# A change to a kernel

A Trainium2 kernel in raw Bass. Each change is traced through the code before it is run; then its result is given, and at the end why.

## The inputs

From the reference program:

~~~python
D_MODEL = 1024
BATCH = 1
SEQ = 1024
DEPTH = 1
HEAD_DIM = 64
N_HEADS = D_MODEL // HEAD_DIM
N_HEADS_SB = N_HEADS // 2
N_HEADS_DIL = N_HEADS - N_HEADS_SB
D_SB = N_HEADS_SB * HEAD_DIM
D_DIL = N_HEADS_DIL * HEAD_DIM
D_IN = 3 * D_SB + 3 * D_DIL
D_FF = 2816
DILATED_PATTERNS = ((128, 1), (512, 4), (2048, 16))
BLOCK = 128
ROPE_THETA = 10000.0
RMS_EPS = 1e-6
HALF_STEP = 0.5
kernel_name = 'hybrid_stickbreak_dilated_macaron'
_drawn_inputs = setup_inputs
def setup_inputs(seed: int = 0) -> dict:
    key = jax.random.key(seed)
    ks = jax.random.split(key, 16)
    def normal(k, shape, scale):
        return jax.random.normal(k, shape, jnp.float32) * scale
    def gain(k, shape):
        return 1.0 + 0.02 * jax.random.normal(k, shape, jnp.float32)
    dm, df = D_MODEL ** -0.5, D_FF ** -0.5
    return {
        'x': normal(ks[0], (BATCH, SEQ, D_MODEL), 1.0),
        'ffn1_norm': gain(ks[1], (DEPTH, D_MODEL)),
        'ffn1_w_gate': normal(ks[2], (DEPTH, D_MODEL, D_FF), dm),
        'ffn1_w_up': normal(ks[3], (DEPTH, D_MODEL, D_FF), dm),
        'ffn1_w_down': normal(ks[4], (DEPTH, D_FF, D_MODEL), df),
        'mix_norm': gain(ks[5], (DEPTH, D_MODEL)),
        'w_in': normal(ks[6], (DEPTH, D_MODEL, D_IN), dm),
        'sb_out_norm': gain(ks[7], (DEPTH, D_SB)),
        'dil_out_norm': gain(ks[8], (DEPTH, D_DIL)),
        'w_out': normal(ks[9], (DEPTH, D_MODEL, D_MODEL), dm),
        'ffn2_norm': gain(ks[10], (DEPTH, D_MODEL)),
        'ffn2_w_gate': normal(ks[11], (DEPTH, D_MODEL, D_FF), dm),
        'ffn2_w_up': normal(ks[12], (DEPTH, D_MODEL, D_FF), dm),
        'ffn2_w_down': normal(ks[13], (DEPTH, D_FF, D_MODEL), df),
        'final_norm': gain(ks[14], (D_MODEL,)),
    }
def setup_inputs(seed=0):
    import zlib
    import numpy as np
    out = dict(_drawn_inputs(seed))
    spreads = {}
    factors = {'ffn1_norm': 5.052,
     'sb_out_norm': 5.703,
     'dil_out_norm': 5.956,
     'ffn2_norm': 8.0,
     'final_norm': 2.873}
    for name, (base, spread) in spreads.items():
        noise = np.random.default_rng([zlib.crc32(name.encode()), seed]).standard_normal(out[name].shape)
        drawn = base * np.exp(spread * noise) if base else spread * noise
        out[name] = jnp.asarray(drawn.astype(out[name].dtype))
    for name, factor in factors.items():
        out[name] = (out[name] * factor).astype(out[name].dtype)
    return out
~~~

## The kernel

This version passes the check below. Parts that the changes do not touch are left out, as marked.

~~~python
from contextlib import ExitStack
import numpy as np
import concourse.bass as bass
from concourse import mybir
F32 = mybir.dt.float32
F32R = mybir.dt.float32r
ALU = mybir.AluOpType
ACT = mybir.ActivationFunctionType
P = 128
SEQ = 1024
D = 1024
DFF = 2816
HEAD = 64
HALF = 512
TT = SEQ // P
KT = D // P
CH = 2
PAIRS = 4
GROUP = D // 2
EPS = 1e-6
SCALE = HEAD ** -0.5
# ... lines 22 to 53 left out
    def turn(self, pe, r, bank, read=0):
        b, half, f = self.b, r // 2, 4 * (r % 2)
# ... lines 56 to 65 left out
        half, f = r // 2, 4 * (r % 2)
# ... lines 67 to 71 left out
        half, f = r // 2, 4 * (r % 2)
# ... lines 73 to 79 left out
def address(eng, value):
    return value if isinstance(value, int) else eng.snap(value)
NP = DFF // (2 * P)
# ... lines 83 to 86 left out
RING = 8
# ... lines 88 to 93 left out
DOWN = ((H11, "w00", 0, True, (0, 0)), (H21, "w10", 4, True, (0, 0)), (HS2, T2_AT, 0, False, (0, 1)),
# ... lines 95 to 99 left out
def ffn_block(nc, b, sem, tag, weights, norm, next_norm, t, scratch, x_src, store, load_x=False, next_weights=None,
              final_gain=None):
    with ExitStack() as ctx:
# ... lines 103 to 114 left out
        rows = t.work[:, :].rearrange("p (t d) -> p t d", d=D)
# ... lines 116 to 157 left out
        TURNS_X = ((0, 0, 0), (0, 4, 4), (1, 4, 4), (1, 0, 4))
# ... lines 159 to 418 left out
        def _(dve):
# ... lines 420 to 511 left out
            for j in range(4):
                dve.scalar_tensor_tensor(out=x_raw[3][:, j, :], in0=b.ps[:, 4 + j, :],
                                         scalar=norm.gain[:, j:j + 1], in1=x_raw[2][:, j, :], op0=ALU.mult,
                                         op1=ALU.subtract).then_inc(x_sum, 1)
# ... lines 516 to 519 left out
            dve.tensor_tensor(x_raw[0], x_raw[2], x_raw[0], ALU.subtract).then_inc(x_sum, 1)
            weight_lo(6)
            weight_lo(7)
            for n in range(PRODUCTS_ALL):
# ... lines 524 to 528 left out
                if n == 2:
                    dve.wait_ge(x_sum, 9)
                    dve.tensor_tensor(x_raw[1], x_raw[1], x_raw[0], ALU.subtract).then_inc(x_sum, 1)
# ... lines 532 to 554 left out
        def _(pe):
            def turn(r):
                half, f, bank = TURNS_X[r]
# ... lines 558 to 561 left out
                for i in range(4):
                    pe.wait_ge(norm.scaled, 4 * half + i + 1)
                    for j in range(4):
                        last = pe.transpose(b.ps[:, bank + j, i * P:(i + 1) * P],
                                            b.scaled[:, i, (f + j) * P:(f + j + 1) * P], b.ident[:, :])
                        if i == 3:
                            last.then_inc(norm.turned, 1)
            def gate_up(n):
# ... lines 570 to 585 left out
                hi, lo = ring(True, n % RING), ring(False, n % RING)
# ... lines 587 to 593 left out
            def down(m):
                i, c = m // NP, m % NP
                _, _, bank, opens, _ = DOWN[i]
                hi, lo = b_op(True, m), b_op(False, m)
# ... lines 598 to 620 left out
            for m in range(STEPS_B):
# ... lines 622 to 625 left out
                    pe.wait_ge(y_added, 4 * 6)
                    next_norm.turn(pe, 0, 4)
# ... lines 628 to 650 stand in the diff
        s -= 1
        if s < 0:
# ... lines 653 to 663 stand in the diff
    if s == STEPS - 1 and project:
        return it + (kind + 1) // 2, (kind + 1) % 2, 0
    return None
# ... lines 667 to 692 stand in the diff
        w_loaded = [sem(f"w_loaded{i}") for i in range(2)]
        w_hi_done, w_split = sem("w_hi_done"), sem("w_split")
        proj_ready, proj_free = sem("proj_ready"), sem("proj_free")
        sb_hi_done = sem("sb_qk_hi_done")
        rot_swapped, rot_cos, rot_sin, rot_sum = (sem(f"rot_{n}") for n in ("swapped", "cos", "sin", "sum"))
        rot_hi_done, rot_split = sem("rot_hi_done"), sem("rot_split")
        z_ready = sem("z_ready")
        gates_ready, products_ready, sb_weights = sem("gates_ready"), sem("products_ready"), sem("sb_weights")
        dil_max, dil_negmax, dil_exp, dil_inv, dil_weights = (
            sem(f"dil_{n}") for n in ("max", "negmax", "exp", "inv", "weights"))
        scores_seen = sem("dil_scores_seen")
# ... lines 704 to 714 stand in the diff
            k = kind + ahead
            return it + k // 2, k % 2
        def run(it, kind):
            return 2 * it + kind
        @block.sync
        def _(sp):
            def load_weights(it, kind, piece):
                n = 3 * kind + piece
                slot = n % 2
                first = address(sp, (6 * it + n) * P)
                sp.wait_ge(w_split, 2 + 6 * it + n - 1)
                sp.dma_start(w_raw[slot][:, :, :], w_in[bass.ds(first, P), :].rearrange(
                    "p (k c) -> p k c", k=KT)).then_inc(w_loaded[slot], 16)
            def load_out_weights(f):
                sp.dma_start(b.w_raw[:, f % 2, :, :], w_out[f * P:(f + 1) * P, :].rearrange(
                    "p (k c) -> p k c", k=KT)).then_inc(out_w_loaded[f % 2], 16)
            def swap_halves(it, kind, j):
                sp.wait_ge(proj_free, 1 + HALVES * run(it, kind) + j + 1)
                for head in range(2):
                    for part in range(2):
                        src = head * HEAD + part * 32
# ... lines 736 to 747 stand in the diff
                if project:
                    load_weights(it1, kind1, V)
                if kind1 == DIL_KIND:
# ... lines 751 to 754 left out
                if kind1 == DIL_KIND:
                    swap_halves(it1, kind1, 2)
                    swap_halves(it1, kind1, 3)
                if not project:
# ... lines 759 to 796 stand in the diff
                                       ).then_inc(sb_weights, 1)
            def split_weights(it, kind, piece):
# ... lines 799 to 801 left out
                pool.tensor_tensor(w_lo[slot][:, :, :], w_raw[slot][:, :, :], w_hi[slot][:, :, :].bitcast(F32),
                                   ALU.subtract).then_inc(w_split, 1)
            def rotate_cos(it, j):
                half = PRODUCTS[j][1]
                n = ROTATED * it + j
                pool.wait_ge(proj_free, 1 + HALVES * run(it, DIL_KIND) + j + 1)
# ... lines 808 to 810 left out
            def step(it, kind, s, project=True, last=False):
                it1, kind1 = pair_of(it, kind, 1)
# ... lines 813 to 848 left out
        def _(act):
            def split_weights(it, kind, piece):
# ... lines 851 to 853 left out
                done = {Q: -2, K: 0, V: 3}[piece]
                if not (piece != V and isinstance(it, int) and run(it, kind) == 0):
# ... lines 856 to 871 stand in the diff
                act.activation(weight[s % 2][a][:, keys], weight[s % 2][a][:, keys], ACT.Exp, scale=SCALE,
                               bias=neg_max[:, c:c + 1], accum_out=row_sum[:, c:c + 1]).then_inc(dil_exp, 1)
# ... lines 874 to 878 left out
            def weights_hi(it, kind, s, j, v_turn):
                n = 1 + TURNS * run(it, kind) + turn_index(s, j, v_turn)
# ... lines 881 to 889 stand in the diff
                               b.ps[:, bank, :].rearrange("p (t h c) -> p t h c", h=2, c=HEAD), ACT.Copy
                               ).then_inc(turn_hi_done, 1)
            def projected(it, kind, j, bank=BANK_PROJ):
                piece, half = PRODUCTS[j]
                cols = slice(half * HALF, (half + 1) * HALF)
                act.wait_ge(proj_ready, 1 + HALVES * run(it, kind) + j + 1)
                if piece == V:
                    act.activation(v_turned[:, :], b.ps[:, bank, :], ACT.Copy).then_inc(proj_free, 1)
                elif kind == SB_KIND:
                    act.activation(qk_hi[kind][piece][:, cols], b.ps[:, bank, :], ACT.Copy
                                   ).then_inc(sb_hi_done, 1)
                else:
                    act.wait_ge(rot_split, 1 + ROTATED * it + j)
                    act.activation(rot_in[:, :], b.ps[:, bank, :], ACT.Copy).then_inc(proj_free, 1)
            def split_out_weights(f):
                if f == 0:
                    act.wait_ge(proj_ready, 1 + HALVES * 2 * PAIRS)
                act.wait_ge(out_w_loaded[f % 2], 16 * (f // 2 + 1))
                act.activation(norm.xn_hi[:, f, :], b.w_raw[:, f % 2, :, :].rearrange("p k c -> p (k c)"), ACT.Copy,
                               scale=group_gain[:, f:f + 1]).then_inc(out_w_hi_done, 1)
            def rotated_hi(it, j):
                piece, half = PRODUCTS[j]
                act.wait_ge(rot_sum, ROTATED * it + j + 1)
                act.activation(qk_hi[DIL_KIND][piece][:, half * HALF:(half + 1) * HALF], rot_out[:, :],
# ... lines 914 to 920 stand in the diff
                nit, nkind, ns = (it, kind, s + 1) if s < STEPS - 1 else (it1, kind1, 0)
                ahead = not (last and s == STEPS - 1)
                leads = nkind == SB_KIND
                if ahead and leads:
                    elementwise(nit, nkind, ns, 0)
# ... lines 926 to 942 stand in the diff
                if project and ENDS.get(s) == 2:
                    split_weights(it1, kind1, V)
                if more_after(it, project) and ENDS.get(s) == 3:
# ... lines 946 to 967 left out
            with act.Fori(0, PAIRS - 1) as it:
                one_run(it, SB_KIND, 2)
                one_run(it, DIL_KIND)
                one_run(it + 1, SB_KIND, 0, 2)
            one_run(PAIRS - 1, SB_KIND, 2)
            one_run(PAIRS - 1, DIL_KIND, project=False, last=True)
# ... lines 974 to 999 stand in the diff
                dve.wait_ge(dil_exp, n)
                dve.reciprocal(row_inv[:, c:c + 1], row_sum[:, c:c + 1]).then_inc(dil_inv, 1)
                dve.wait_ge(dil_inv, n)
                dve.tensor_scalar(weight[s % 2][a][:, keys], weight[s % 2][a][:, keys], row_inv[:, c:c + 1], None,
                                  ALU.mult).then_inc(dil_weights, 1)
# ... lines 1005 to 1008 left out
                    masked_max(it, s, a)
            def weights_lo(it, kind, s, j, v_turn):
# ... lines 1011 to 1019 stand in the diff
                dve.tensor_tensor(v_both[kind][:, part, :, HEAD:P],
                                  b.ps[:, bank, :].rearrange("p (t h c) -> p t h c", h=2, c=HEAD),
# ... lines 1022 to 1034 stand in the diff
                dve.wait_ge(sb_hi_done, ROTATED * it + j + 1)
                dve.tensor_tensor(qk_lo[SB_KIND][piece][:, cols], b.ps[:, bank, :],
                                  qk_hi[SB_KIND][piece][:, cols].bitcast(F32), ALU.subtract
                                  ).then_inc(proj_free, 1)
            def rotate(it, j):
                half = PRODUCTS[j][1]
                cols = slice(half * HALF, (half + 1) * HALF)
                n = ROTATED * it + j
                dve.wait_ge(rot_swapped, 64 * (n + 1))
                dve.tensor_tensor(rot_swap[:, :], rot_swap[:, :], sin_sb[:, cols], ALU.mult).then_inc(rot_sin, 1)
                dve.wait_ge(rot_sin, n + 1)
                dve.wait_ge(rot_cos, n + 1)
                dve.tensor_tensor(rot_out[:, :], rot_out[:, :], rot_swap[:, :], ALU.add).then_inc(rot_sum, 1)
            def rotated_lo(it, j):
                piece, half = PRODUCTS[j]
                cols = slice(half * HALF, (half + 1) * HALF)
                dve.wait_ge(rot_hi_done, ROTATED * it + j + 1)
# ... lines 1052 to 1054 left out
            def step(it, kind, s, project=True, last=False):
                it1, kind1 = pair_of(it, kind, 1)
                nit, nkind, ns = (it, kind, s + 1) if s < STEPS - 1 else (it1, kind1, 0)
                ahead = not (last and s == STEPS - 1)
                rot = None
                if project and kind1 == DIL_KIND and ENDS.get(s - 1, HALVES) < ROTATED:
                    rot = (it1, ENDS[s - 1])
                leads = nkind == DIL_KIND
                if ahead and leads:
                    elementwise(nit, nkind, ns, 0)
# ... lines 1065 to 1086 stand in the diff
            def one_run(it, kind, first=0, end=STEPS, project=True, last=False):
                for s in range(first, end):
                    step(it, kind, s, project, last)
            norm.lo_part(dve, 2, 0)
            for j in range(HALVES):
                if j < ROTATED:
                    projected_lo(0, j, first_bank(j))
                if j == 0:
                    norm.lo_part(dve, 3, 0)
# ... lines 1096 to 1103 stand in the diff
            ones.then_inc(tables_ready, 1)
            elementwise(0, SB_KIND, 0, 0)
            elementwise(0, SB_KIND, 0, 1)
# ... lines 1107 to 1114 left out
        def _(pe):
            def project(it, kind, u0, u1, bank=BANK_PROJ, ahead=0):
                for u in range(u0, u1):
                    j, k = u // KT, u % KT
                    piece, half = PRODUCTS[j]
                    n = 3 * kind + piece
                    hi, lo = w_hi[n % 2], w_lo[n % 2]
                    cols = slice(half * HALF, (half + 1) * HALF)
                    out = b.ps[:, bank, :]
                    if k == 0:
                        pe.wait_ge(w_split, 2 + 6 * it + n + 1)
                        if not (ahead and j == 0):
                            pe.wait_ge(proj_free, 1 + HALVES * run(it, kind) + j - ahead)
                    pe.matmul(out, hi[:, k, :], norm.xn_hi[:, k, cols], start=(k == 0), stop=False)
                    pe.matmul(out, hi[:, k, :], norm.xn_lo[:, k, cols], start=False, stop=False)
                    last = pe.matmul(out, lo[:, k, :], norm.xn_hi[:, k, cols], start=False, stop=(k == KT - 1))
# ... lines 1131 to 1183 stand in the diff
                if before is not None:
                    pe.wait_ge(turn_split, before)
                for t in range(4):
                    last = pe.transpose(b.ps[:, bank, t * P:(t + 1) * P], v_turned[:, t * P:(t + 1) * P],
# ... lines 1188 to 1204 stand in the diff
                if bank:
                    it0, kind0, s0, _ = bank
                    weighted_values(*bank, not (isinstance(it0, int) and it0 == PAIRS - 1 and kind0 == DIL_KIND))
            def step(it, kind, s, proj=True, last=False):
                it1, kind1 = pair_of(it, kind, 1)
                nit, nkind, ns = (it, kind, s + 1) if s < STEPS - 1 else (it1, kind1, 0)
                if not (last and s == STEPS - 1):
                    scores(nit, nkind, ns)
# ... lines 1213 to 1228 stand in the diff
            pe.sem_inc(proj_free, 1)
            pe.sem_inc(proj_ready, 1)
            pe.sem_inc(pv_ready, 4)
            pe.sem_inc(o_copied, 1)
            pe.sem_inc(rot_split, 1)
            pe.sem_inc(z_ready, 1)
            norm.turn(pe, 2, 0)
            for j in range(HALVES):
                if j == 2:
                    pe.wait_ge(norm.lo, 16)
# ... lines 1239 to 1250 left out
            one_run(PAIRS - 1, SB_KIND, 2)
            one_run(PAIRS - 1, DIL_KIND, proj=False, last=True)
# ... lines 1253 to 1269 stand in the diff
        def sb(name, shape, dt=F32):
            return ctx.enter_context(nc.sbuf_tensor(f"out_{name}", shape, dt))
# ... lines 1272 to 1277 left out
        x_loaded = [sem(f"out_x_loaded{t}") for t in range(TT // 2)]
# ... lines 1279 to 1288 left out
        COLS = 2 * OQ // P
        @block.sync
        def _(sp):
# ... lines 1292 to 1315 left out
        def _(pool):
            for n in range(2 * QUARTERS):
                first = n % 2 * (KT // 2)
                pool.wait_ge(o_squared, n + 1)
                pool.tensor_tensor(o_sq[:, first:first + 2, :], o_sq[:, first:first + 2, :],
                                   o_sq[:, first + 2:first + 4, :], ALU.add).then_inc(o_halved, 1)
# ... lines 1322 to 1325 left out
        def _(act):
# ... lines 1327 to 1337 left out
            def roots(q):
                act.wait_ge(sums_ready, q + 1)
                act.activation(root[:, q * COLS:(q + 1) * COLS], b.ps[:, BANK_SUM[q], 0:COLS], ACT.Sqrt,
                               scale=1.0 / GROUP, bias=b.eps[:, 0:1]).then_inc(root_done, 1)
# ... lines 1342 to 1351 left out
        def _(dve):
# ... lines 1353 to 1360 left out
            def reciprocals(q):
                cols = slice(q * COLS, (q + 1) * COLS)
                dve.wait_ge(root_done, q + 1)
                dve.reciprocal(rstd[:, cols], root[:, cols]).then_inc(rstd_done, 1)
# ... lines 1365 to 1368 left out
            for t in range(TT):
# ... lines 1370 to 1378 left out
                for half in range(2):
                    cols = slice(half * HALF, (half + 1) * HALF)
# ... lines 1381 to 1390 left out
        def _(pe):
# ... lines 1392 to 1401 left out
            for t in range(TT):
                tok = slice(t * P, (t + 1) * P)
                for half in range(2):
                    cols = slice(half * HALF, (half + 1) * HALF)
# ... lines 1406 to 1423 left out
    def __init__(self, sb, work=None):
        self.work = sb("work", [P, TT * D]) if work is None else work
        self.xr_hi, self.xr_lo = (sb(f"x_operands_{n}", [P, 3, 4, HALF], F32R) for n in ("hi", "lo"))
        self.wr_hi, self.wr_lo = (sb(f"w_ring_{n}", [P, 4, HALF], F32R) for n in ("hi", "lo"))
# ... lines 1428 to 1430 left out
def constants():
    half = HEAD // 2
    inv_freq = np.float32(10000.0) ** (-np.arange(half, dtype=np.float32) / np.float32(half))
    ang = (np.arange(SEQ, dtype=np.float32)[None, :] * inv_freq[:, None]).astype(np.float32).astype(np.float64)
    cos, sin = np.cos(ang).astype(np.float32), np.sin(ang).astype(np.float32)
    cos_rows = np.concatenate([cos] * 4)
# ... lines 1437 to 1448 stand in the diff
    with ExitStack() as ctx:
        def sem(name):
            return ctx.enter_context(nc.semaphore(name))
        def sb(name, shape, dt=F32):
            return ctx.enter_context(nc.sbuf_tensor(name, shape, dt))
        b = Buffers()
        b.ps = ctx.enter_context(nc.psum_tensor("banks", [P, 8, HALF], F32))
        b.ident = sb("ident_sb", [P, P])
# ... lines 1457 to 1462 left out
        b.first_pair = [sb(f"first_{n}", [P, KT, SEQ], F32R) for n in ("hi", "lo")]
# ... lines 1464 to 1467 left out
        mix_norm = Norm(sem, "mix_norm", b, gains[:, 1, :], *b.first_pair)
        ffn2_norm = Norm(sem, "ffn2_norm", b, gains[:, 3, :], None, None)
        final_norm = Norm(sem, "final_norm", b, None, None, None)
        scratch = (nc.dram_tensor("h_operands", [NP, P, 7, HALF], F32, kind="Internal").ap(),
                   nc.dram_tensor("down_operands", [NP, P, 2, 2, HALF], F32, kind="Internal").ap())
        with ExitStack() as first:
# ... lines 1474 to 1480 stand in the diff
            with (nc.sbuf_tensor("out_o_hi", [P, KT, SEQ], F32R) as o_hi,
                  nc.sbuf_tensor("out_o_lo", [P, KT, SEQ], F32R) as o_lo):
                output_block(nc, b, sem, b.first_pair, (o_hi, o_lo), o_dram, x_dram)
# ... lines 1484 to 1500 left out
        "mix_norm": feature_tiles(i["mix_norm"]),
# ... lines 1502 to 1518 left out
~~~

## The check

Each version is built for the chip and then run in the instruction-level simulator with its race detector on. The run must end, and the outputs must be finite and agree with the reference within bounds. A version can fail by a data race, a semaphore race, a deadlock, NaN or inf, wrong values, a read of memory that it has not written, or a refusal by the build. The simulator fills memory that was never written with NaN and refuses most reads of bytes that still belong to an earlier tile.

## Change 1, to the kernel above

~~~diff
--- before.py
+++ after.py
@@ -628,23 +628,28 @@
                 if next_weights is not None and m == 6 * NP + 8:
                     next_norm.turn(pe, 1, 4, 4)
 STEPS = 8
-QG = 256
 SB_KIND, DIL_KIND = 0, 1
 HALVES = 6
 Q, K, V = 0, 1, 2
 PRODUCTS = ((Q, 0), (K, 0), (Q, 1), (K, 1), (V, 0), (V, 1))
 ROTATED = 4
 ROTATE_BEHIND = 1
-UNITS = ((1, 3), (0, 2, 2), (1, 0, 4, 3), (0, 3, 3, 0, 2), (2, 6), (0, 2, 2), (0, 3, 1, 1), (0, 2, 2, 2, 1))
+UNITS = ((2, 2), (2, 2), (2, 4, 2), (3, 2, 3), (2, 1, 3, 2), (2, 1, 3, 2), (2, 1, 3, 1, 0), (0, 0, 1, 0, 0))
 ENDS = {next(s for s in range(STEPS) if sum(map(sum, UNITS[:s + 1])) >= KT * (j + 1)): j for j in range(HALVES)}
-TURNS = 22
+def ends_before(s, j):
+    return s in ENDS and units_between(s, j)[0] < KT * (ENDS[s] + 1) <= units_between(s, j)[1]
+def turned_tiles(s, j):
+    return [(a, k) for a in range(2) for k in range(s + 1)][4 * j:4 * j + 4]
+def banks_of(s):
+    return (s + 2) // 2
+def bank_count(s):
+    return sum(banks_of(u) for u in range(s))
+BANKS = bank_count(STEPS)
+TURNS = BANKS + 2
 def turn_index(s, j, v_turn):
-    return 1 + sum(u % 4 + 1 for u in range(s)) + j + (v_turn and s == STEPS - 1)
-def bank_count(s):
-    return sum(u % 4 + 1 for u in range(s))
-BANKS = bank_count(STEPS)
-def wt_part(s, j):
-    return 2 * ((bank_count(s) + j) % 4)
+    return 1 + bank_count(s) + j + (v_turn and s == STEPS - 1)
+def wt_slot(s, j):
+    return (bank_count(s) + j) % 4
 def banks_back(it, kind, s, j, n):
     while j < n:
         n -= j + 1
@@ -653,11 +658,11 @@
             if isinstance(it, int) and it == 0 and kind == 0:
                 return None
             it, kind, s = (it, 0, STEPS - 1) if kind == 1 else (it - 1, 1, STEPS - 1)
-        j = s % 4
+        j = banks_of(s) - 1
     return it, kind, s, j - n
 def values_done(it, kind, s, j):
     bank = banks_back(it, kind, s, j, 2)
-    return bank[:3] if bank and bank[3] == bank[2] % 4 else None
+    return bank[:3] if bank and bank[3] == banks_of(bank[2]) - 1 else None
 def v_turned_in(it, kind, s, project):
     if s == 0:
         return it, kind, 1
@@ -667,26 +672,25 @@
 def units_between(s, j):
     start = sum(map(sum, UNITS[:s])) + sum(UNITS[s][:j])
     return start, start + UNITS[s][j]
-def heads_block(nc, b, sem, norm, w_in, neg_mask, log_count, cos, sin, o_dram, w_out, group_gain):
+def heads_block(nc, b, sem, norm, w_in, mask, log_count, cos, sin, o_dram, w_out, group_gain):
     with ExitStack() as ctx:
         def sb(name, shape, dt=F32):
             return ctx.enter_context(nc.sbuf_tensor(f"heads_{name}", shape, dt))
         cos_sb, sin_sb = sb("cos", [P, SEQ]), sb("sin", [P, SEQ])
         log_count_sb = sb("log_count", [P, SEQ])
-        neg_f = sb("neg_f", [P, P])
-        wt_hi = sb("wt_hi", [P, TT, QG], F32R)
-        wt_lo = sb("wt_lo", [P, TT, QG], F32R)
-        o_stage = sb("o_stage", [P, SEQ])
+        mask_f = sb("mask_f", [P, 4, P])
+        wt = sb("wt", [P, 4, 4, 2, P], F32R)
+        o_stage = sb("o_stage", [HEAD, 2, SEQ])
         w_raw, w_hi, w_lo = [b.w_raw[:, i, :, :] for i in range(2)], b.w_hi, b.w_lo
         qk_hi = [[sb(f"{n}_hi{kind}", [P, SEQ], F32R) for n in "qk"] for kind in range(2)]
         qk_lo = [[sb(f"{n}_lo{kind}", [P, SEQ], F32R) for n in "qk"] for kind in range(2)]
         v_both = [sb(f"v_both{kind}", [P, TT, 2, P], F32R) for kind in range(2)]
-        o_low = sb("o_low", [HEAD, QG])
+        o_low = sb("o_low", [HEAD, 2, P])
         v_turned = sb("v_feature_major", [P, HALF])
         weight = [[b.scaled[:, 2 * s + a, :] for a in range(2)] for s in range(2)]
         stay = [[sb(f"stay{s}{a}", [P, SEQ + 1]) for a in range(2)] for s in range(2)]
         rot_in, rot_swap, rot_out = sb("rot_in", [P, HALF]), sb("rot_swap", [P, HALF]), sb("rot_out", [P, HALF])
-        neg_r, ident_r = sb("neg_r", [P, P], F32R), sb("ident_r", [P, P], F32R)
+        mask_r = sb("mask_r", [P, 4, P], F32R)
         row_max, neg_max, row_sum, row_inv = (sb(n, [P, 4]) for n in ("row_max", "neg_max", "row_sum", "row_inv"))
         tables_loaded = sem("tables_loaded")
         tables_ready = sem("tables_ready")
@@ -704,11 +708,19 @@
         turned, turn_hi_done, turn_split = sem("turned"), sem("turn_hi_done"), sem("turn_split")
         out_w_loaded = [sem(f"out_w_loaded{i}") for i in range(2)]
         out_w_hi_done, out_w_gained, out_w_split = (sem(f"out_w_{n}") for n in ("hi_done", "gained", "split"))
-        pv_ready, o_low_done, o_copied = sem("pv_ready"), sem("o_low_done"), sem("o_copied")
+        pv_ready, o_low_done, o_low_sum, o_copied = (
+            sem("pv_ready"), sem("o_low_done"), sem("o_low_sum"), sem("o_copied"))
         o_stored = [sem(f"o_stored{h}") for h in range(2)]
         block = ctx.enter_context(nc.Block())
         BANK_PV, BANK_TURN, BANK_PROJ = 4, 5, 7
-        z = [b.ps[:, 2 * a:2 * a + 2, :].rearrange("p a c -> p (a c)") for a in range(2)]
+        z_banks = [b.ps[:, 2 * a:2 * a + 2, :].rearrange("p a c -> p (a c)") for a in range(2)]
+        values = b.ps[:, BANK_PV, :].rearrange("p (a n c) -> p a n c", a=2, n=2)
+        def n_keys(s):
+            return P * (s + 1)
+        def z_first(s):
+            return P if s == 4 else 0
+        def z_of(s, a):
+            return z_banks[a][:, z_first(s):z_first(s) + n_keys(s)]
         def first_bank(j):
             return (BANK_PV, BANK_PROJ)[j % 2]
         def pair_of(it, kind, ahead):
@@ -736,12 +748,13 @@
                         dst = head * HEAD + (1 - part) * 32
                         sp.dma_start(rot_swap[dst:dst + 32, :], rot_in[src:src + 32, :]
                                      ).then_inc(rot_swapped, 16)
-            def store_head(it, kind, head):
-                rows = slice(head * HEAD, (head + 1) * HEAD)
-                first = address(sp, kind * GROUP + it * P + head * HEAD)
-                sp.wait_ge(o_copied, 1 + STEPS * run(it, kind) + 4 * head + 4)
-                sp.dma_start(o_dram[bass.ds(first, HEAD), :], o_stage[rows, :]
-                             ).then_inc(o_stored[head], 16)
+            def store_part(it, kind, part):
+                cols = slice(part * HALF, (part + 1) * HALF)
+                sp.wait_ge(o_copied, 1 + STEPS * run(it, kind) + 4 * part + 4)
+                for head in range(2):
+                    first = address(sp, kind * GROUP + it * P + head * HEAD)
+                    sp.dma_start(o_dram[bass.ds(first, HEAD), cols], o_stage[:, head, cols]
+                                 ).then_inc(o_stored[part], 16)
             def one_run(it, kind, project=True, more=True):
                 it1, kind1 = pair_of(it, kind, 1)
                 it2, kind2 = pair_of(it, kind, 2)
@@ -759,38 +772,39 @@
                     for f in range(2, KT):
                         sp.wait_ge(out_w_split, f - 1)
                         load_out_weights(f)
-                store_head(it, kind, 0)
+                store_part(it, kind, 0)
                 if more:
                     load_weights(it2, kind2, K)
                 elif project:
                     sp.wait_ge(w_split, 2 + 6 * PAIRS)
                     load_out_weights(0)
                     load_out_weights(1)
-                store_head(it, kind, 1)
+                store_part(it, kind, 1)
             sp.sem_inc(w_split, 4)
             sp.sem_inc(w_hi_done, 2)
             sp.sem_inc(w_loaded[0], 16)
             sp.sem_inc(w_loaded[1], 16)
             load_weights(0, 0, V)
             sp.wait_ge(b.x_stored, 16 * TT)
-            for dst, src in ((neg_f, neg_mask), (log_count_sb, log_count), (cos_sb, cos), (sin_sb, sin)):
-                sp.dma_start(dst[:, :], src[:, :]).then_inc(tables_loaded, 16)
+            for dst, src in ((mask_f[:, :, :], mask), (log_count_sb[:, :], log_count), (cos_sb[:, :], cos),
+                             (sin_sb[:, :], sin)):
+                sp.dma_start(dst, src).then_inc(tables_loaded, 16)
             load_weights(0, 1, Q)
             load_weights(0, 1, K)
-            sp.sem_inc(o_stored[0], 16)
-            sp.sem_inc(o_stored[1], 16)
+            sp.sem_inc(o_stored[0], 32)
+            sp.sem_inc(o_stored[1], 32)
             with sp.Fori(0, PAIRS - 1) as it:
                 one_run(it, SB_KIND)
                 one_run(it, DIL_KIND)
             one_run(PAIRS - 1, SB_KIND, more=False)
             one_run(PAIRS - 1, DIL_KIND, project=False, more=False)
             for h in range(2):
-                sp.wait_ge(o_stored[h], 16 * (2 * PAIRS + 1))
+                sp.wait_ge(o_stored[h], 32 * (2 * PAIRS + 1))
         @block.gpsimd
         def _(pool):
             def products(it, s):
                 for a in range(2):
-                    nk = P * (2 * (s % 4) + a + 1)
+                    nk = n_keys(s)
                     beta = weight[s % 2][a][:, SEQ - nk:SEQ]
                     pool.wait_ge(products_ready, 2 * STEPS * it + 2 * s + a + 1)
                     pool.tensor_tensor(beta, beta, stay[s % 2][a][:, SEQ - nk + 1:SEQ + 1], ALU.mult
@@ -856,16 +870,16 @@
                     act.wait_ge(proj_ready, 1 + HALVES * run(it, kind) + done)
                 act.activation(w_hi[slot][:, :, :], w_raw[slot][:, :, :], ACT.Copy).then_inc(w_hi_done, 1)
             def gates(it, s, a):
-                nk = P * (2 * (s % 4) + a + 1)
+                nk = n_keys(s)
                 keys = slice(SEQ - nk, SEQ)
                 act.wait_ge(z_ready, 1 + 2 * STEPS * run(it, SB_KIND) + 2 * s + a + 1)
                 if not (isinstance(it, int) and it == 0 and s == 0):
                     act.wait_ge(turned, stage_free(it, SB_KIND, s))
-                act.activation(weight[s % 2][a][:, keys], z[a][:, 0:nk], ACT.Sigmoid, scale=SCALE)
-                act.activation(stay[s % 2][a][:, keys], z[a][:, 0:nk], ACT.Sigmoid, scale=-SCALE
+                act.activation(weight[s % 2][a][:, keys], z_of(s, a), ACT.Sigmoid, scale=SCALE)
+                act.activation(stay[s % 2][a][:, keys], z_of(s, a), ACT.Sigmoid, scale=-SCALE
                                ).then_inc(gates_ready, 1)
             def exponentials(it, s, a):
-                nk = P * (2 * (s % 4) + a + 1)
+                nk = n_keys(s)
                 keys = slice(SEQ - nk, SEQ)
                 c = 2 * (s % 2) + a
                 act.wait_ge(dil_negmax, 2 * STEPS * it + 2 * s + a + 1)
@@ -881,9 +895,10 @@
                 bank = BANK_TURN + turn_index(s, j, v_turn) % 2
                 act.wait_ge(pv_ready, BANKS * run(it, kind) + bank_count(s) + j + 1)
                 act.wait_ge(turned, n + 1)
-                for dst, cols in turn_parts(wt_hi, s, j):
-                    last = act.activation(dst, b.ps[:, bank, cols], ACT.Copy)
-                last.then_inc(turn_hi_done, 1)
+                tiles = len(turned_tiles(s, j))
+                act.activation(wt[:, wt_slot(s, j), 0:tiles, 0, :],
+                               b.ps[:, bank, 0:tiles * P].rearrange("p (t c) -> p t c", c=P), ACT.Copy
+                               ).then_inc(turn_hi_done, 1)
             def v_hi_part(it, kind, half, n, bank):
                 act.wait_ge(turned, n + 1)
                 act.activation(v_both[kind][:, 4 * half:4 * half + 4, :, 0:HEAD],
@@ -914,7 +929,7 @@
                                ACT.Copy).then_inc(rot_hi_done, 1)
             def values_low(it, kind, s):
                 act.wait_ge(pv_ready, 4 + BANKS * run(it, kind) + bank_count(s + 1))
-                act.activation(o_low[:, :], b.ps[HEAD:P, BANK_PV, 0:QG], ACT.Copy
+                act.activation(o_low[:, :, :], values[HEAD:P, :, 0, :], ACT.Copy
                                ).then_inc(o_low_done, 1)
             def step(it, kind, s, project=True, last=False):
                 it1, kind1 = pair_of(it, kind, 1)
@@ -926,17 +941,19 @@
                 if v_turned_in(it, kind, s, project):
                     i = turn_index(s, -1, True)
                     v_hi_part(*v_turned_in(it, kind, s, project), 1 + TURNS * run(it, kind) + i, BANK_TURN + i % 2)
-                for j in range(s % 4 + 1):
+                for j in range(banks_of(s)):
+                    if project and ends_before(s, j):
+                        projected(it1, kind1, ENDS[s])
                     weights_hi(it, kind, s, j, project)
                     if values_done(it, kind, s, j):
                         values_low(*values_done(it, kind, s, j))
                     if ahead and not leads and j == 0:
                         elementwise(nit, nkind, ns, 0)
-                    if ahead and j == (0 if leads else min(1, s % 4)):
+                    if ahead and j == (0 if leads else min(1, banks_of(s) - 1)):
                         elementwise(nit, nkind, ns, 1)
                 if project and kind1 == DIL_KIND and ENDS.get(s - 1, HALVES) < ROTATED:
                     rotated_hi(it1, ENDS[s - 1])
-                if project and s in ENDS:
+                if project and ends_before(s, banks_of(s)):
                     projected(it1, kind1, ENDS[s])
                 if project and s == 0:
                     split_weights(it1, kind1, K)
@@ -974,26 +991,25 @@
         @block.vector
         def _(dve):
             def scan(it, s, a):
-                nk = P * (2 * (s % 4) + a + 1)
+                nk = n_keys(s)
                 dve.wait_ge(gates_ready, 2 * STEPS * it + 2 * s + a + 1)
                 back = stay[s % 2][a][:, SEQ - nk:SEQ][:, ::-1]
                 dve.tensor_tensor_scan(back, back, back, 1.0, ALU.mult, ALU.min).then_inc(products_ready, 1)
             def masked_max(it, s, a):
-                i = 2 * (s % 4) + a
-                nk = P * (i + 1)
+                nk = n_keys(s)
                 keys = slice(SEQ - nk, SEQ)
                 c = 2 * (s % 2) + a
                 dve.wait_ge(z_ready, 1 + 2 * STEPS * run(it, DIL_KIND) + 2 * s + a + 1)
                 dve.wait_ge(turned, stage_free(it, DIL_KIND, s))
                 dve.wait_ge(tables_loaded, 16 * 4)
                 dve.sem_inc(scores_seen, 1)
-                dve.tensor_tensor_reduce(weight[s % 2][a][:, keys], z[a][:, 0:nk], log_count_sb[:, keys], 1.0,
+                dve.tensor_tensor_reduce(weight[s % 2][a][:, keys], z_of(s, a), log_count_sb[:, keys], 1.0,
                                          -3e38, ALU.add, ALU.max, row_max[:, c:c + 1]).then_inc(dil_max, 1)
                 dve.wait_ge(dil_max, 2 * STEPS * it + 2 * s + a + 1)
                 dve.tensor_scalar(neg_max[:, c:c + 1], row_max[:, c:c + 1], -SCALE, None, ALU.mult
                                   ).then_inc(dil_negmax, 1)
             def normalize(it, s, a):
-                nk = P * (2 * (s % 4) + a + 1)
+                nk = n_keys(s)
                 keys = slice(SEQ - nk, SEQ)
                 c = 2 * (s % 2) + a
                 n = 2 * STEPS * it + 2 * s + a + 1
@@ -1011,9 +1027,11 @@
                 n = 1 + TURNS * run(it, kind) + turn_index(s, j, v_turn)
                 bank = BANK_TURN + turn_index(s, j, v_turn) % 2
                 dve.wait_ge(turn_hi_done, n + 1)
-                for (dst, cols), (hi, _) in zip(turn_parts(wt_lo, s, j), turn_parts(wt_hi, s, j)):
-                    last = dve.tensor_tensor(dst, b.ps[:, bank, cols], hi.bitcast(F32), ALU.subtract)
-                last.then_inc(turn_split, 1)
+                tiles = len(turned_tiles(s, j))
+                dve.tensor_tensor(wt[:, wt_slot(s, j), 0:tiles, 1, :],
+                                  b.ps[:, bank, 0:tiles * P].rearrange("p (t c) -> p t c", c=P),
+                                  wt[:, wt_slot(s, j), 0:tiles, 0, :].bitcast(F32), ALU.subtract
+                                  ).then_inc(turn_split, 1)
             def v_lo_part(it, kind, half, n, bank):
                 dve.wait_ge(turn_hi_done, n + 1)
                 part = slice(4 * half, 4 * half + 4)
@@ -1022,13 +1040,15 @@
                                   v_both[kind][:, part, :, 0:HEAD].bitcast(F32), ALU.subtract
                                   ).then_inc(turn_split, 1)
             def values_out(it, kind, s):
-                head, g = s // 4, s % 4
-                rows = slice(head * HEAD, (head + 1) * HEAD)
-                if g == 0:
-                    dve.wait_ge(o_stored[head], 16 * (run(it, kind) + 1))
-                dve.wait_ge(o_low_done, STEPS * run(it, kind) + s + 1)
-                dve.tensor_tensor(o_stage[rows, g * QG:(g + 1) * QG], b.ps[0:HEAD, BANK_PV, 0:QG], o_low[:, :],
-                                  ALU.add).then_inc(o_copied, 1)
+                if s % 4 == 0:
+                    dve.wait_ge(o_stored[s // 4], 32 * (run(it, kind) + 1))
+                n = STEPS * run(it, kind) + s + 1
+                dve.wait_ge(o_low_done, n)
+                dve.tensor_tensor(o_low[:, :, :], values[0:HEAD, :, 1, :], o_low[:, :, :], ALU.add
+                                  ).then_inc(o_low_sum, 1)
+                dve.wait_ge(o_low_sum, n)
+                dve.tensor_tensor(o_stage[:, :, s * P:(s + 1) * P], values[0:HEAD, :, 0, :], o_low[:, :, :], ALU.add
+                                  ).then_inc(o_copied, 1)
             def projected_lo(it, j, bank=BANK_PROJ):
                 piece, half = PRODUCTS[j]
                 cols = slice(half * HALF, (half + 1) * HALF)
@@ -1065,22 +1085,24 @@
                 if v_turned_in(it, kind, s, project):
                     i = turn_index(s, -1, True)
                     v_lo_part(*v_turned_in(it, kind, s, project), 1 + TURNS * run(it, kind) + i, BANK_TURN + i % 2)
-                for j in range(s % 4 + 1):
+                for j in range(banks_of(s)):
+                    if project and kind1 == SB_KIND and ends_before(s, j) and ENDS[s] < ROTATED:
+                        projected_lo(it1, ENDS[s])
                     weights_lo(it, kind, s, j, project)
                     if values_done(it, kind, s, j):
                         values_out(*values_done(it, kind, s, j))
                     if ahead and not leads and j == 0:
                         elementwise(nit, nkind, ns, 0)
-                    if ahead and j == (0 if leads else min(1, s % 4)):
+                    if ahead and j == (0 if leads else min(1, banks_of(s) - 1)):
                         elementwise(nit, nkind, ns, 1)
-                    if j == min(ROTATE_BEHIND, s % 4) and rot:
+                    if j == min(ROTATE_BEHIND, banks_of(s) - 1) and rot:
                         rotate(*rot)
                 if ahead and nkind == DIL_KIND:
                     normalize(nit, ns, 0)
                     normalize(nit, ns, 1)
                 if rot:
                     rotated_lo(*rot)
-                if project and kind1 == SB_KIND and ENDS.get(s, HALVES) < ROTATED:
+                if project and kind1 == SB_KIND and ends_before(s, banks_of(s)) and ENDS[s] < ROTATED:
                     projected_lo(it1, ENDS[s])
                 if last and s == STEPS - 1:
                     values_out(it, kind, s)
@@ -1096,8 +1118,7 @@
                 if j == 4:
                     v_lo_part(0, 0, 0, 0, BANK_TURN + 1)
             dve.wait_ge(tables_loaded, 16 * 4)
-            dve.tensor_copy(neg_r[:, :], neg_f[:, :])
-            dve.tensor_copy(ident_r[:, :], b.ident[:, :])
+            dve.tensor_copy(mask_r[:, :, :], mask_f[:, :, :])
             for s in range(2):
                 for a in range(2):
                     ones = dve.memset(stay[s][a][:, SEQ:SEQ + 1], 1.0)
@@ -1131,53 +1152,49 @@
                     if k == KT - 1:
                         last.then_inc(proj_ready, 1)
             def scores(it, kind, s):
-                head, g = s // 4, s % 4
-                rows = slice(head * HEAD, (head + 1) * HEAD)
                 (q_hi, k_hi), (q_lo, k_lo) = qk_hi[kind], qk_lo[kind]
-                if s in (0, 2):
+                if s in (0, 4):
                     if kind == SB_KIND:
                         pe.wait_ge(proj_free, 1 + HALVES * run(it, kind) + (2 if s == 0 else 4))
                     else:
                         pe.wait_ge(rot_split, 1 + ROTATED * it + (2 if s == 0 else 4))
-                for a in range(2):
-                    i = 2 * g + a
-                    nk = P * (i + 1)
-                    if s > 0 or kind == DIL_KIND:
-                        before = (it, kind, s - 1) if s > 0 else (it, SB_KIND, STEPS - 1)
-                        if before[1] == SB_KIND:
-                            pe.wait_ge(gates_ready, 2 * STEPS * before[0] + 2 * before[2] + a + 1)
-                        else:
-                            pe.wait_ge(dil_max, 2 * STEPS * before[0] + 2 * before[2] + a + 1)
-                    elif not (isinstance(it, int) and it == 0):
-                        pe.wait_ge(dil_max, 2 * STEPS * it - 2 + a + 1)
-                    qt = slice(i * P, (i + 1) * P)
-                    for c0 in range(0, nk, HALF):
-                        c1 = min(nk, c0 + HALF)
-                        out = z[a][:, c0:c1]
-                        pe.matmul(out, q_hi[rows, qt], k_hi[rows, c0:c1], start=True, stop=False)
-                        if kind == SB_KIND and c1 == nk:
-                            pe.matmul(z[a][:, nk - P:nk], ident_r[:, :], neg_r[:, :], start=False, stop=False)
-                        pe.matmul(out, q_hi[rows, qt], k_lo[rows, c0:c1], start=False, stop=False)
-                        last = pe.matmul(out, q_lo[rows, qt], k_hi[rows, c0:c1], start=False, stop=True)
-                    last.then_inc(z_ready, 1)
+                if s > 0 or kind == DIL_KIND:
+                    before = (it, kind, s - 1) if s > 0 else (it, SB_KIND, STEPS - 1)
+                    if before[1] == SB_KIND:
+                        pe.wait_ge(gates_ready, 2 * STEPS * before[0] + 2 * before[2] + 2)
+                    else:
+                        pe.wait_ge(dil_max, 2 * STEPS * before[0] + 2 * before[2] + 2)
+                elif not (isinstance(it, int) and it == 0):
+                    pe.wait_ge(dil_max, 2 * STEPS * it)
+                nk, qt = n_keys(s), slice(s * P, (s + 1) * P)
+                heads = [slice(a * HEAD, (a + 1) * HEAD) for a in range(2)]
+                c0 = 0
+                while c0 < nk:
+                    c1 = min(nk, c0 + HALF - (z_first(s) + c0) % HALF)
+                    out = [z_of(s, a)[:, c0:c1] for a in range(2)]
+                    for a, rows in enumerate(heads):
+                        pe.matmul(out[a], q_hi[rows, qt], k_hi[rows, c0:c1], start=True, stop=False)
+                    if kind == SB_KIND and c1 == nk:
+                        for half in range(2):
+                            for a, rows in enumerate(heads):
+                                pe.matmul(z_of(s, a)[:, nk - P:nk], mask_r[rows, 2 + half, :], mask_r[rows, half, :],
+                                          start=False, stop=False)
+                    for a, rows in enumerate(heads):
+                        pe.matmul(out[a], q_hi[rows, qt], k_lo[rows, c0:c1], start=False, stop=False)
+                    for a, rows in enumerate(heads):
+                        last = pe.matmul(out[a], q_lo[rows, qt], k_hi[rows, c0:c1], start=False, stop=True)
+                        if c1 == nk:
+                            last.then_inc(z_ready, 1)
+                    c0 = c1
             def turn_weights(it, kind, s, j, v_turn):
-                g = s % 4
                 n = turn_index(s, j, v_turn)
-                if j == 0:
-                    if kind == SB_KIND:
-                        pe.wait_ge(sb_weights, 2 * STEPS * it + 2 * s + 2)
-                    else:
-                        pe.wait_ge(dil_weights, 2 * STEPS * it + 2 * s + 2)
+                tiles = turned_tiles(s, j)
+                pe.wait_ge(sb_weights if kind == SB_KIND else dil_weights, 2 * STEPS * it + 2 * s + tiles[-1][0] + 1)
                 pe.wait_ge(turn_split, 1 + TURNS * run(it, kind) + n - 1)
-                for kk in range(2):
-                    for a in range(2):
-                        key, i = 2 * j + kk, 2 * g + a
-                        if key > i:
-                            continue
-                        col = SEQ - P * (i + 1) + key * P
-                        c = (2 * kk + a) * P
-                        last = pe.transpose(b.ps[:, BANK_TURN + n % 2, c:c + P],
-                                            weight[s % 2][a][:, col:col + P], b.ident[:, :])
+                for i, (a, k) in enumerate(tiles):
+                    col = SEQ - n_keys(s) + k * P
+                    last = pe.transpose(b.ps[:, BANK_TURN + n % 2, i * P:(i + 1) * P],
+                                        weight[s % 2][a][:, col:col + P], b.ident[:, :])
                 last.then_inc(turned, 1)
             def turn_v(it, kind, half, bank, before):
                 pe.wait_ge(proj_free, 1 + HALVES * run(it, kind) + ROTATED + half + 1)
@@ -1188,17 +1205,12 @@
                                         b.ident[:, :])
                 last.then_inc(turned, 1)
             def weighted_values(it, kind, s, j, v_turn):
-                head, g = s // 4, s % 4
                 pe.wait_ge(turn_split, 1 + TURNS * run(it, kind) + turn_index(s, j, v_turn) + 1)
                 if j == 0:
                     pe.wait_ge(o_copied, 1 + STEPS * run(it, kind) + s)
-                for kk in range(2):
-                    k, part = 2 * j + kk, wt_part(s, j) + kk
-                    end = k == 2 * g + 1
-                    cols = slice(P, QG) if end else slice(0, QG)
-                    out, v = b.ps[:, BANK_PV, cols], v_both[kind][:, k, head, :]
-                    pe.matmul(out, v, wt_hi[:, part, cols], start=(k == 0), stop=False)
-                    last = pe.matmul(out, v, wt_lo[:, part, cols], start=False, stop=end)
+                for i, (a, k) in enumerate(turned_tiles(s, j)):
+                    last = pe.matmul(values[:, a, :, :], v_both[kind][:, k, a, :], wt[:, wt_slot(s, j), i, :, :],
+                                     start=(k == 0), stop=(k == s))
                 last.then_inc(pv_ready, 1)
             def values_behind(it, kind, s, j, n):
                 bank = banks_back(it, kind, s, j, n)
@@ -1213,16 +1225,16 @@
                 if v_turned_in(it, kind, s, proj):
                     i = turn_index(s, -1, True)
                     turn_v(*v_turned_in(it, kind, s, proj), BANK_TURN + i % 2, 1 + TURNS * run(it, kind) + i - 1)
-                for j in range(s % 4 + 1):
+                for j in range(banks_of(s)):
                     if proj:
                         project(it1, kind1, *units_between(s, j))
                     turn_weights(it, kind, s, j, proj)
                     values_behind(it, kind, s, j, 2)
                 if proj:
-                    project(it1, kind1, *units_between(s, s % 4 + 1))
+                    project(it1, kind1, *units_between(s, banks_of(s)))
                 if last and s == STEPS - 1:
-                    values_behind(it, kind, s, s % 4, 1)
-                    values_behind(it, kind, s, s % 4, 0)
+                    values_behind(it, kind, s, banks_of(s) - 1, 1)
+                    values_behind(it, kind, s, banks_of(s) - 1, 0)
             def one_run(it, kind, first=0, end=STEPS, proj=True, last=False):
                 for s in range(first, end):
                     step(it, kind, s, proj, last)
@@ -1253,17 +1265,12 @@
 def stage_free(it, kind, s):
     v_turn = not (isinstance(it, int) and it == PAIRS - 1 and kind == DIL_KIND)
     if s < 2:
-        n = turn_index(s + STEPS - 2, (s - 2) % 4, True) + 1 - TURNS
+        n = turn_index(s + STEPS - 2, banks_of(s + STEPS - 2) - 1, True) + 1 - TURNS
     else:
-        n = turn_index(s - 2, (s - 2) % 4, v_turn) + 1
+        n = turn_index(s - 2, banks_of(s - 2) - 1, v_turn) + 1
     return 1 + TURNS * (2 * it + kind) + n
 def more_after(it, project):
     return project and not (isinstance(it, int) and it == PAIRS - 1)
-def turn_parts(dst, s, j):
-    part = wt_part(s, j)
-    if j < s % 4:
-        return [(dst[:, part:part + 2, :], slice(0, 2 * QG))]
-    return [(dst[:, part, :], slice(0, QG)), (dst[:, part + 1, P:QG], slice(QG + P, 2 * QG))]
 OQ = 256
 def output_block(nc, b, sem, w_split_buffers, o_split_buffers, o_dram, x_dram):
     with ExitStack() as ctx:
@@ -1437,12 +1444,14 @@
     sin_rows = np.concatenate([-sin, sin] * 2)
     ident = np.eye(P, dtype=np.float32)
     neg = np.where(np.arange(P)[None, :] < np.arange(P)[:, None], 0.0, NEG).astype(np.float32)
+    row = np.arange(P) % HEAD
+    mask = np.stack([neg[row], neg[row + HEAD], ident[row], ident[row + HEAD]], axis=1)
     dist = (SEQ - P) + np.arange(P)[:, None] - np.arange(SEQ)[None, :]
     count = np.zeros((P, SEQ))
     for window, dilation in ((128, 1), (512, 4), (2048, 16)):
         count += (dist >= 0) & (dist <= window) & (dist % dilation == 0)
     log_count = np.where(count > 0, np.log(np.maximum(count, 1.0)) / SCALE, NEG).astype(np.float32)
-    return {"ident_c": ident, "neg_c": neg, "log_count_c": log_count, "cos_c": cos_rows, "sin_c": sin_rows}
+    return {"ident_c": ident, "mask_c": mask, "log_count_c": log_count, "cos_c": cos_rows, "sin_c": sin_rows}
 def build(nc, a, out):
     x_dram = nc.dram_tensor("x_between", [SEQ, D], F32, kind="Internal").ap()
     o_dram = nc.dram_tensor("o_between", [D, SEQ], F32, kind="Internal").ap()
@@ -1474,7 +1483,7 @@
             t = FfnTiles(lambda name, shape, dt=F32: first.enter_context(nc.sbuf_tensor(f"ffn1_{name}", shape, dt)))
             ffn_block(nc, b, sem, "ffn1", (a["ffn1_w_gate"], a["ffn1_w_up"], a["ffn1_w_down"]), ffn1_norm, mix_norm,
                       t, scratch, a["x"], x_dram, load_x=True, next_weights=a["w_in"])
-        heads_block(nc, b, sem, mix_norm, a["w_in"], a["neg_c"], a["log_count_c"], a["cos_c"], a["sin_c"], o_dram,
+        heads_block(nc, b, sem, mix_norm, a["w_in"], a["mask_c"], a["log_count_c"], a["cos_c"], a["sin_c"], o_dram,
                     a["w_out"], gains[:, 2, :])
         with nc.sbuf_tensor("x_second", [P, TT * D], F32) as work:
             b.x = work[:, :].rearrange("p (t d) -> p t d", d=D)
~~~

### Trace

1. The diff in order.
- Schedule helpers: `UNITS`, `ends_before`, `turned_tiles`, `banks_of`, `TURNS`, `wt_slot`, `banks_back`, `values_done`.
- Tiles: `mask_f`/`mask_r` replace `neg_f`/`neg_r`/`ident_r`; `wt` replaces `wt_hi`/`wt_lo`; `o_stage` and `o_low` are reshaped. New semaphore `o_low_sum`; views `values`, `z_of`.
- Sync: `store_part`, tables load, `o_stored` in 32s.
- Pool, ACT and DVE: `n_keys(s)`, single-instruction turn copies, a two-add `values_out`, `projected` possibly inside the bank loop.
- PE: `scores` for both heads per step, `turn_weights`, `weighted_values`.
- `stage_free` and the constant `mask_c`.

2. Counts. `banks_of` for s=0..7 is 1,1,2,2,3,3,4,4, so `BANKS`=20 and `TURNS`=22. The `UNITS` rows have lengths 2,2,3,3,4,4,5,5, which is banks+1, and sum to 4,4,8,8,8,8,7,1 = 48 = 6·8. Cumulative: 4,8,16,24,32,40,47,48. `ENDS` = {1:0, 2:1, 3:2, 4:3, 5:4, 7:5}. `turned_tiles` gives 2(s+1) tiles: 2 in one bank at s=0, 6 in two at s=2, 16 in four at s=7. None is lost.

3. Turn indices. `turn_index(0,-1)`=0 for V half 1; s=6 ends at 1+12+3=16; V half 0 of the next run takes 17; s=7 takes 18 to 21. There is neither gap nor overlap. 22 is even, so bank parity 5/6 carries across runs. `turn_weights` waits `turn_split >= 1+22*run+n-1`, so turn n-2 in the same bank has been split. This agrees.

4. Does `wt` get overwritten while PE reads it? The slot is the bank index modulo 4, and 20 divides by 4. ACT waits `pv_ready >= 20*run+b+1`; with the initial 4, that means banks through b-4 are multiplied. DVE writes the low half only after `turn_hi_done`. PE reads after `turn_split`. Ordered.

5. Banks two behind. At (2,0), `banks_back` goes s=1 with n=1, then s=0 with n=0: bank (0,0). At (1,0) it reaches (7,3) of the previous run; at (0,0), (7,2). At (4,1) it yields (3,1), the last of s=3. So each bank is multiplied once. First run with it=0: None. In the last step the calls with n=1 and n=0 cover (7,2) and (7,3).

6. Two groups in bank 4. For a=0 and a=1, `start=(k==0)`. Could head 1's start destroy head 0? By the Trainium skill's PSUM page a first matmul clears the bits of the whole bank × quadrants, not the data. The tile order is all a=0 keys and then all a=1 keys, so head 0's group is complete when head 1 starts, and its data stays. Then head 1's later matmuls add to its own columns 256..511. At s=3, bank 0 is exactly a=0 k0..3 and bank 1 is a=1. Values are kept.

7. Arithmetic. lhsT `v_both[:, k, a, :]` is 64 high columns then 64 low; rhs is hi 128 then lo 128. Wanted: rows 0-63 n=0 (hi·hi), rows 0-63 n=1 (hi·lo), rows 64-127 n=0 (lo·hi). `values_low` copies the third, `values_out` adds the second and then the first. Each add has one PSUM input, as VectorE requires, and starts at partition 0.

8. `o_low` hazards. The in-place add bumps `o_low_sum` and the second add waits for n=8*run+s+1, one bump per call. Can ACT overwrite `o_low` for s+1 early? It waits for all banks of s+1; PE's bank (s+1,0) waits `o_copied >= 1+8*run+s+1`, bumped by the second add. Closed. PE likewise cannot write bank 4 while ACT or DVE reads it.

9. Stores. DVE at s=0 and s=4 waits `o_stored[s//4] >= 32*(run+1)`; initial 32, two DMAs of 16 per run. Could a partial mixture reach the value? The next run's DMAs need `o_copied` that follows this wait, so only the full 32 meets it. The final wait of 288 = 32·9 matches. The store waits for `o_copied` 1+8*run+4·part+4, the four steps that fill those columns.

10. Scores. s=4: nk=640, `z_first`=128, so chunks [0,384) end at column 512 and [384,640) lie in the next bank; s=5 gives 512+256. Each matmul stays in one bank, and the mask block [nk-128,nk) lies in the last chunk. Do heads in different row tiles collide? Head 0 writes banks 0-1, head 1 banks 2-3, so row tiles never share a bank. `z_ready` is bumped on the last matmul of each head; PE matmuls complete in order by the skill's TensorE page. Before overwriting, PE waits for both heads' readers (+2, or `dil_max >= 16*it` across runs).

11. Mask. `mask` rows p hold neg[p%64], neg[p%64+64], ident[p%64], ident[p%64+64]. Two K=64 products, (slot 2, slot 0) and (slot 3, slot 1), sum to neg in full. `mask_r` is copied by DVE after `tables_loaded` 64; four DMAs still bump it. `mask_c` is float32 [128,4,128], the shape of `mask_f`. How inputs are declared is left out.

12. Projection order. For s=1..5 the ends fall at index banks_of(s), so ACT and DVE serve them after the loop. Only s=7 ends inside, at j=2, with V half 1. PE issues unit 47 before turn (7,2); ACT calls `projected` before `weights_hi(7,2)`. Does ACT overwrite `v_turned` while the half-0 transposes read it? Those are issued at the start of step 7, before unit 47, and ACT waits for that unit's `proj_ready`. Does a cycle arise? Before unit 47 PE needs values (6,3), whose split is past, and (7,0) comes after; `values_out(6)` sits at slot (7,1). No cycle.

13. V half 0 now ends at s=5 rather than 6. `v_turned` last held this run's half 1, turned at s=0. PE's unit 40 at s=6 waits `proj_free` for j=4, bumped by ACT at the end of step 5. The V split at s=3 waits for `proj_ready` +3, reached at step 3's end, and unit 32 opens step 5. Rotations j=0..3 stay one step behind, at s=2..5.

14. `turn_weights` waits for the last tile's head: at s=3, +1 for bank 0 and +2 for bank 1. Both bumps come from one engine in order. `stage_free` uses the last bank of s-2: for s=0, 16+1-22=-5, earlier in the previous run. `weight` and `stay` are free by then.

15. Space. `mask_f`/`mask_r` add 2.5 KiB net, `o_stage` 4 KiB, `wt` stays 16 KiB. The total cannot be formed, since declarations of `b` are left out; about 6.5 KiB growth is the residual risk.

16. Forecast. No count disagrees. The riskiest new access is the second group opened in bank 4, closed by the a-then-k order of `turned_tiles` and by the `o_copied` wait. A pass is expected, with a refusal over space as the remaining doubt.

Verdict before the run: it passes the check (chance of passing: 83 in 100).

### Result

The version passed the check. It also gave the right result on a Trainium2 chip.

## Why change 1 passed

A near version deadlocked:

~~~text
DeadlockException: Deadlock detected!
simulate(): machine quiescent with 26 timeline(s) still parked — deadlock:
  core 0 I-6485: parked on SemWait { wait: SyncWait { sync_type: semaphore, id: 166, ant_name: Some("proj_free"), wait_mode: sem_ge_reg, wait_value: None, wait_reg: Some("SP_tmp_6482") }, receive_overhead_ns: 0 }
  core 0 I-6738: parked on SemWait { wait: SyncWait { sync_type: semaphore, id: 176, ant_name: Some("products_ready"), wait_mode: sem_ge_reg, wait_value: None, wait_reg: Some("Pool_tmp_6735") }, receive_overhead_ns: 35 }
[cut]
~~~

From that version to this one:

~~~diff
--- before.py
+++ after.py
@@ -635,5 +635,5 @@
 ROTATED = 4
 ROTATE_BEHIND = 1
-UNITS = ((2, 2), (2, 3), (1, 3, 2), (2, 2, 3), (1, 1, 3, 2), (1, 2, 3, 2), (1, 1, 3, 2, 1), (0, 0, 2, 1, 0))
+UNITS = ((2, 2), (2, 2), (2, 4, 2), (3, 2, 3), (2, 1, 3, 2), (2, 1, 3, 2), (2, 1, 3, 1, 0), (0, 0, 1, 0, 0))
 ENDS = {next(s for s in range(STEPS) if sum(map(sum, UNITS[:s + 1])) >= KT * (j + 1)): j for j in range(HALVES)}
 def ends_before(s, j):
~~~

The easiest place to break was ACT's `act.wait_ge(rot_split, 1 + ROTATED * it + j)` in `projected`. While project is on in a stick-break run, product j waits there for the split of product j-1, and ACT's own `rotated_hi` must come first. `rotated_hi` follows the bank loop.

The new `UNITS` gives `ENDS` = {1:0, 2:1, 3:2, 4:3, 5:4, 7:5}. Products 0 to 3 each end at index `banks_of(s)`, so `projected` is issued after `rotated_hi` of the preceding product.

The near `UNITS` gives {1:0, 3:1, 4:2, 5:3, 6:4, 7:5}. Product 2 ends in step 4 with unit 23, which index 1 covers (`units_between` gives 23 and 24), inside the loop of three banks. ACT waits there for product 1's split. That needs `rotated_lo`, which waits `rot_hi_done`, which ACT issues only after the loop. DVE then stalls in `weights_lo` on `turn_hi_done`.

The message fits: SP on `proj_free`, likely `swap_halves` for product 2, and Pool on `products_ready`, with DVE stalled. It names no ACT wait in the printed part, and the `rot_split` increment that each split makes is left out (only the initial `pe.sem_inc(rot_split, 1)` is printed). The deciding rule, that ACT must issue `rotated_hi` before waiting on its result, comes from the code.

The trace in hindsight. The forecast was right. Steps 12 and 13 came nearest: step 12 found that s=1..5 end at index `banks_of(s)` and are served after the loop, and step 13 that rotations run one step behind. Neither joined these to the `rot_split` wait in `projected`; the question "Does a cycle arise?" was tested only for unit 47. The riskiest place named in step 16, the second group in bank 4, is closed correctly but is not where the near version broke.

Steps 11 and 15 left input declarations and the space total open; the result settles both. The chip run gave the right result.

To carry over. When a table moves where products finish inside a step, recompute each finishing index and check that no engine waits on a semaphore whose chain needs an instruction that the same engine issues later in that step.
